# A change to a kernel

A Trainium2 kernel in Tile for eight cores. Each change is traced through the code before it is run; then its result is given, and at the end why.

## The inputs

From the reference program:

~~~python
D_MODEL = 1024
BATCH = 1
SEQ = 1024
DEPTH = 1
N_MIXERS = 2
N_HGRN = (DEPTH + N_MIXERS - 1) // N_MIXERS
N_CONV = DEPTH // N_MIXERS
HGRN_EXPAND = 128
HGRN_HEADS = D_MODEL // HGRN_EXPAND
HGRN_DK = HGRN_EXPAND
HGRN_FDIM = HGRN_HEADS * HGRN_DK
HGRN_DV = D_MODEL // HGRN_HEADS
HGRN_CHUNK = 64
CONV_WIDTH = 31
FFN_CONV_WIDTH = 3
D_FF = 2816
N_MOD = 6
EPS = 1e-6
kernel_name = "hybrid_hgrn2_conformer_convffn_adaln"
_drawn_inputs = setup_float32
def setup_float32(seed: int = 0) -> dict:
    key = jax.random.key(0)
    ks = jax.random.split(key, 24)
    D, F = D_MODEL, D_FF
    nrm = lambda k, shape, s: jax.random.normal(k, shape, jnp.float32) * s
    return {
        "x": nrm(ks[0], (BATCH, SEQ, D), 1.0),
        "c": nrm(ks[1], (BATCH, D), 1.0),
        "ada_w": nrm(ks[2], (DEPTH, D, N_MOD * D), 0.5 * D ** -0.5),
        "ada_b": nrm(ks[3], (DEPTH, N_MOD * D), 0.02),
        "pre_mix_g": 1.0 + nrm(ks[4], (DEPTH, D), 0.02),
        "post_mix_g": 1.0 + nrm(ks[5], (DEPTH, D), 0.02),
        "pre_ffn_g": 1.0 + nrm(ks[6], (DEPTH, D), 0.02),
        "post_ffn_g": 1.0 + nrm(ks[7], (DEPTH, D), 0.02),
        "hgrn_w_in": nrm(ks[8], (N_HGRN, D, 2 * HGRN_FDIM + 2 * D), D ** -0.5),
        "hgrn_lb_logits": nrm(ks[9], (DEPTH + 1, HGRN_FDIM), 1.0),
        "hgrn_gnorm_g": 1.0 + nrm(ks[10], (N_HGRN, HGRN_DV), 0.02),
        "hgrn_w_out": nrm(ks[11], (N_HGRN, D, D), D ** -0.5),
        "conv_w_in": nrm(ks[12], (N_CONV, D, 2 * D), D ** -0.5),
        "conv_b_in": nrm(ks[13], (N_CONV, 2 * D), 0.02),
        "conv_dw_w": nrm(ks[14], (N_CONV, CONV_WIDTH, D), CONV_WIDTH ** -0.5),
        "conv_dw_b": nrm(ks[15], (N_CONV, D), 0.02),
        "conv_ln_g": 1.0 + nrm(ks[16], (N_CONV, D), 0.02),
        "conv_ln_b": nrm(ks[17], (N_CONV, D), 0.02),
        "conv_w_out": nrm(ks[18], (N_CONV, D, D), D ** -0.5),
        "conv_b_out": nrm(ks[19], (N_CONV, D), 0.02),
        "ffn_w_up": nrm(ks[20], (DEPTH, D, 2 * F), D ** -0.5),
        "ffn_dw_w": nrm(ks[21], (DEPTH, FFN_CONV_WIDTH, 2 * F), FFN_CONV_WIDTH ** -0.5),
        "ffn_dw_b": nrm(ks[22], (DEPTH, 2 * F), 0.02),
        "ffn_w_down": nrm(ks[23], (DEPTH, F, D), F ** -0.5),
    }
def setup_float32(seed=0):
    import zlib
    import numpy as np
    out = dict(_drawn_inputs(seed))
    spreads = {}
    factors = {'pre_mix_g': 7.453,
     'post_mix_g': 8.0,
     'pre_ffn_g': 20.739,
     'post_ffn_g': 34.09,
     'hgrn_gnorm_g': 8.0,
     'ffn_dw_b': 21.505}
    for name, (base, spread) in spreads.items():
        noise = np.random.default_rng([zlib.crc32(name.encode()), seed]).standard_normal(out[name].shape)
        drawn = base * np.exp(spread * noise) if base else spread * noise
        out[name] = __import__('jax').numpy.asarray(drawn.astype(out[name].dtype))
    for name, factor in factors.items():
        out[name] = (out[name] * factor).astype(out[name].dtype)
    return out
def setup_inputs():
    return {k: jnp.asarray(v).astype(jnp.bfloat16) for k, v in setup_float32(0).items()}
~~~

## The kernel

This version passes the check below. Lines that stand in the diff are not repeated here, as marked.

~~~python
from concourse import mybir
import concourse.bass as bass
dt = mybir.dt
BF, F32 = dt.bfloat16, dt.float32
ACT = mybir.ActivationFunctionType
ALU = mybir.AluOpType
EPS = 1e-6
GROUP = [list(range(8))]
def input_shard_spec():
    return {}
def bc(ap, axis, n):
    ap = ap.unsqueeze(axis)
    shape = list(ap.shape)
    shape[axis] = n
    return ap.to_broadcast(shape)
def kernel(tc, ins, outs):
    nc = tc.nc
    v, s, g, t, sp = nc.vector, nc.scalar, nc.gpsimd, nc.tensor, nc.sync
    x = ins["x"][0]
    ada = ins["ada_w"][0]
    w_in = ins["hgrn_w_in"][0]
    wu_d = ins["ffn_w_up"][0]
    wd_d = ins["ffn_w_down"][0]
    out = outs[0][0]
    act = s.activation
    pid = sp.partition_id()
    pid_v = v.partition_id()
    P = tc.sbuf_pool(name="P", bufs=1)
    p = P.__enter__()
    PS = tc.psum_pool(name="PS", bufs=1)
    ps = PS.__enter__()
# ... lines 32 to 38 stand in the diff
                d.ins,
                dma_chain[-depth].ins.name,
                mybir.DependencyInfo(mybir.DependencyClass.Sync, mybir.DependencyReason.DATA),
# ... lines 42 to 79 stand in the diff
        sp.dma_start(
            out=w4[:, :, n, :],
            in_=w_in[:, bass.ds(pid * 128 + n * 1024, 128)].rearrange("(k p) c -> p k c", p=128),
# ... lines 83 to 190 stand in the diff
                junk = m.tile([128, 1024], BF, name="junk", bufs=2)
                if b == 0:
                    act(junk[:], xt[:, b, :], ACT.Square, accum_out=ssx[:, 2 * i + b : 2 * i + b + 1])
                else:
# ... lines 195 to 206 stand in the diff
                for b in range(4):
                    t.transpose(tp[:, kk, b * 128 : (b + 1) * 128], xns[b][:, (k0 + kk) * 128 : (k0 + kk + 1) * 128], ident[:])
            for kk in range(2):
# ... lines 210 to 300 stand in the diff
            bc(amask[:].bitcast(dt.uint16), 1, 4),
            at[:].rearrange("p m c j l -> p m (c j l)"),
        )
        kvs = []
        for half in range(2):
            kv = ps.tile([128, 4, 128], F32, name="kv", tag="kv", bufs=2)
            rows_ = slice(half * 64, half * 64 + 64)
            for b in range(4):
                t.matmul(kv[:, b, :], keT[rows_, b, :], vt[rows_, 4 * h + b, :], start=True, stop=True)
            kvs.append(kv)
        for q4 in range(2):
            gi = 2 * h + q4
            for c in range(4):
                cc_ = 4 * q4 + c
                kvc = kvs[cc_ % 2][:, cc_ // 2, :]
                cur = S32[gi][:, c, :]
                if gi == 0 and c == 0:
# ... lines 318 to 325 stand in the diff
                c = 8 * h + 2 * b + half
# ... lines 327 to 342 stand in the diff
            rso[:].rearrange("p (b l) -> p b l", l=128),
        )
        if h == 0:
# ... lines 346 to 361 stand in the diff
        for q in range(4):
            t.matmul(bp[:, q, :], bc(A3[:, hh * 4 + q], 1, 128), identf[:], start=True, stop=True)
        v.tensor_copy(Brow[:, hh * 512 : (hh + 1) * 512], bp[:].rearrange("p q c -> p (q c)"))
    xT = p.tile([128, 8, 130], BF, name="xT")
    xp = ps.tile([128, 8, 128], BF, name="xp", tag="tp", bufs=2)
    for k in range(8):
        t.transpose(xp[:, k, :], xo[:, k * 128 : (k + 1) * 128], ident[:])
    s.copy(xT[:, :, 2:130], xp[:])
    xhp = ps.tile([128, 8, 16], BF, name="xhp", tag="ms")
    for k in range(8):
        t.transpose(xhp[:, k, :], xh[:, k * 128 : (k + 1) * 128], ident[0:16, 0:16])
    xhs = p.tile([128, 8, 18], BF, name="xhs")
    v.memset(xhs[:, :, 0:2], 0.0)
    v.tensor_copy(xhs[:, :, 2:18], xhp[:])
    v.tensor_copy(xT[:, :, 0:2], xhs[:, :, bass.ds(pid_v * 2, 2)])
    hm = p.tile([128, 2], BF, name="hm")
    v.tensor_copy(hm[:], hmask[:, bass.ds(pid_v * 128, 2)])
    oR = p.tile([128, 8, 130], BF, name="oR")
    with tc.collective(replica_groups=GROUP, shared_outs=[oR[:]], sems=1, stream="a2a") as cc:
        (r_,) = cc.sems
        n = cc.remote_dma_broadcast_einops(oR[:], send[:], remote_sem=r_, rearrange="R p S f -> S p R f")
        cc.wait_inc(r_, n, acquire=[oR[:]])
    M.__exit__(None, None, None)
    PS.__exit__(None, None, None)
    L = tc.sbuf_pool(name="L", bufs=1, reuse_waits="tile")
    l = L.__enter__()
# ... lines 388 to 402 stand in the diff
            mm = 3 * q + i
# ... lines 404 to 482 stand in the diff
    L.__exit__(None, None, None)
    P.__exit__(None, None, None)
~~~

## The check

Each version is built for the chip and then run in the instruction-level simulator with its race detector on. The run must end, and the outputs must be finite and agree with the reference within bounds. A version can fail by a data race, a semaphore race, a deadlock, NaN or inf, wrong values, a read of memory that it has not written, or a refusal by the build. The simulator fills memory that was never written with NaN and refuses most reads of bytes that still belong to an earlier tile. Tile gives a tile its slot at its first write; tiles of one tag take their slots in the order in which the code first writes them, while other ready work may be reordered; a deadlock over slots is found when the kernel is built.

## Change 1, to the kernel above

~~~diff
--- before.py
+++ after.py
@@ -32,7 +32,7 @@
     M = tc.sbuf_pool(name="M", bufs=1)
     m = M.__enter__()
     dma_chain = []
-    def wload(dst, src, depth=3):
+    def wload(dst, src, depth=2):
         d = sp.dma_start(out=dst, in_=src)
         if len(dma_chain) >= depth:
             tc.add_manual_dep(
@@ -42,38 +42,34 @@
                 reason="throttle",
             )
         dma_chain.append(d)
-    crow = p.tile([8, 128], BF, name="crow")
-    sp.dma_start(out=crow[:], in_=ins["c"][0].rearrange("(k p) -> k p", p=128))
-    ada1 = m.tile([128, 8, 2, 128], BF, name="ada1")
-    for j in range(2):
-        sp.dma_start(
-            out=ada1[:, :, j, :],
-            in_=ada[:, bass.ds(pid * 128 + j * 1024, 128)].rearrange("(k p) c -> p k c", p=128),
+    def after(inst, prev):
+        tc.add_manual_dep(
+            inst.ins,
+            prev.ins.name,
+            mybir.DependencyInfo(mybir.DependencyClass.NoSync, mybir.DependencyReason.DATA),
+            reason="order",
         )
-    rowA = p.tile([128, 128], BF, name="rowA")
-    rowB = p.tile([128, 128], BF, name="rowB")
-    g.memset(rowA[:], 0.0)
-    g.memset(rowB[:], 0.0)
-    def rows(dst, lo, src):
+        return inst
+    NLE = "natural_log_exp_and_others"
+    tab0 = s.preload_act_table_set(NLE)
+    crow = p.tile([1, 128], BF, name="crow")
+    sp.dma_start(out=crow[:], in_=ins["c"][0][bass.ds(pid * 128, 128)].unsqueeze(0))
+    adaA = m.tile([128, 2048], BF, name="adaA")
+    sp.dma_start(out=adaA[:], in_=ada[bass.ds(pid * 128, 128), 0:2048])
+    adaB = m.tile([128, 4096], BF, name="adaB")
+    rowA = p.tile([112, 128], BF, name="rowA")
+    rowB = p.tile([88, 128], BF, name="rowB")
+    rowC = p.tile([59, 128], BF, name="rowC")
+    dww = ins["ffn_dw_w"][0]
+    def rows(dst, lo, src, eng):
         n = src.shape[0] // 128
-        s.dma_start(out=dst[lo : lo + n, :], in_=src.rearrange("(k p) -> k p", p=128))
-    a_rows = [(0, "pre_mix_g"), (8, "post_mix_g"), (16, "pre_ffn_g"), (24, "post_ffn_g"), (32, "ffn_dw_b")]
-    dww = ins["ffn_dw_w"][0]
-    sp.dma_start(
-        out=rowB[88:94, :],
-        in_=ins["ada_b"][0].rearrange("(j c) -> j c", c=1024)[:, bass.ds(pid * 128, 128)],
-    )
-    for lo, nm in a_rows:
-        rows(rowA, lo, ins[nm][0])
-    rows(rowA, 76, dww[2])
-    rows(rowA, 120, ins["hgrn_gnorm_g"][0])
-    sp.dma_start(out=rowA[121:123, :], in_=ins["hgrn_lb_logits"][:, bass.ds(pid * 128, 128)])
-    rows(rowB, 0, dww[0])
-    rows(rowB, 44, dww[1])
+        eng.dma_start(out=dst[lo : lo + n, :], in_=src.rearrange("(k p) -> k p", p=128))
+    rows(rowC, 0, ins["ada_b"][0], s)
+    rows(rowC, 48, ins["pre_mix_g"][0], s)
+    w4 = m.tile([128, 8, 4, 128], BF, name="w4")
     xb = []
-    w4 = m.tile([128, 8, 4, 128], BF, name="w4")
     def load_x(i):
-        xt = m.tile([128, 2, 1024], BF, name="xt", bufs=3)
+        xt = m.tile([128, 2, 1024], BF, name="xt", bufs=4)
         sp.dma_start(out=xt[:], in_=x[i * 256 : (i + 1) * 256, :].rearrange("(b p) d -> p b d", p=128))
         xb.append(xt)
     def load_w4(n):
@@ -83,108 +79,117 @@
         )
     load_x(0)
     load_x(1)
+    sp.dma_start(out=rowC[57:59, :], in_=ins["hgrn_lb_logits"][:, bass.ds(pid * 128, 128)])
     load_w4(1)
+    load_x(2)
+    load_x(3)
     load_w4(0)
     load_w4(2)
     load_w4(3)
-    load_x(2)
-    load_x(3)
-    ada2 = m.tile([128, 8, 4, 128], BF, name="ada2")
-    for j in range(4):
-        sp.dma_start(
-            out=ada2[:, :, j, :],
-            in_=ada[:, bass.ds(pid * 128 + (j + 2) * 1024, 128)].rearrange("(k p) c -> p k c", p=128),
-        )
+    sp.dma_start(out=adaB[:], in_=ada[bass.ds(pid * 128, 128), 2048:6144])
     xo = m.tile([128, 1024], BF, name="xo")
     sp.dma_start(out=xo[:], in_=x[bass.ds(pid * 128, 128), :])
+    hT = m.tile([128, 8, 1024], BF, name="hT")
+    ident = p.tile([128, 128], BF, name="ident")
+    v.memset(ident[:], 1.0)
+    g.affine_select(out=ident[:], in_=ident[:], pattern=[[-1, 128]], compare_op=ALU.is_equal, fill=0.0, base=0, channel_multiplier=1)
+    epst = p.tile([128, 1], F32, name="epst")
+    v.memset(epst[:], EPS)
+    rows(rowC, 56, ins["hgrn_gnorm_g"][0], g)
     xh = m.tile([16, 1024], BF, name="xh")
-    for b in range(8):
-        s.dma_start(out=xh[2 * b : 2 * b + 2, :], in_=x[b * 128 + 126 : b * 128 + 128, :])
+    g.dma_start(out=xh[:], in_=x.rearrange("(b t) d -> b t d", t=128)[:, 126:128, :])
+    rows(rowA, 0, ins["post_mix_g"][0], g)
+    rows(rowA, 8, ins["pre_ffn_g"][0], g)
+    rows(rowA, 16, ins["post_ffn_g"][0], g)
+    rows(rowA, 24, ins["ffn_dw_b"][0], g)
+    rows(rowA, 68, dww[2], g)
+    rows(rowB, 0, dww[0], g)
+    rows(rowB, 44, dww[1], g)
     wo = p.tile([128, 8, 1024], BF, name="wo", tag="wo")
     for k in range(0, 8, 2):
         wload(wo[:, k : k + 2, :], ins["hgrn_w_out"][0, k * 128 : (k + 2) * 128, :].rearrange("(k p) c -> p k c", p=128))
     wu0 = p.tile([128, 8, 2, 1408], BF, name="wu0")
-    for k in range(8):
-        for ab in range(2):
-            wload(wu0[:, k, ab, :], wu_d[k * 128 : (k + 1) * 128, ab * 2816 : ab * 2816 + 1408])
-    ident = p.tile([128, 128], BF, name="ident")
-    v.memset(ident[:], 1.0)
-    g.affine_select(out=ident[:], in_=ident[:], pattern=[[-1, 128]], compare_op=ALU.is_equal, fill=0.0, base=0, channel_multiplier=1)
-    identf = p.tile([128, 128], F32, name="identf")
-    v.tensor_copy(identf[:], ident[:])
-    ones = p.tile([128, 128], BF, name="ones")
-    v.memset(ones[:], 1.0)
-    amask = m.tile([128, 128], BF, name="amask")
-    v.memset(amask[:], 1.0)
-    g.affine_select(out=amask[:], in_=amask[:], pattern=[[1, 128]], compare_op=ALU.is_ge, fill=0.0, base=0, channel_multiplier=-1)
-    g.affine_select(out=amask[:, 64:128], in_=amask[:, 64:128], pattern=[[0, 64]], compare_op=ALU.is_ge, fill=0.0, base=-64, channel_multiplier=1)
-    smask = m.tile([128, 512], F32, name="smask")
-    g.memset(smask[:], 1.0)
-    g.memset(smask[:].rearrange("p (c l) -> p c l", l=64)[:, :, 0:1], 0.0)
-    hmask = p.tile([128, 1024], BF, name="hmask")
-    g.memset(hmask[:], 1.0)
-    g.memset(hmask[:, 0:2], 0.0)
-    epst = p.tile([128, 1], F32, name="epst")
-    v.memset(epst[:], EPS)
-    atm = [m.tile([128, 4, 128], BF, name=f"atm{h}") for h in range(2)]
-    kis = [[m.tile([128, 8, 64], BF, name=f"ki{h}_{i}") for i in range(1, 4)] for h in range(2)]
-    for h in range(2):
-        g.memset(atm[h][:], 0.0)
-        for i in range(2):
-            g.memset(kis[h][i][:], 0.0)
-    send = m.tile([128, 8, 130], BF, name="send")
-    g.memset(send[:, 0, 0:2], 0.0)
-    cps = ps.tile([128, 8], BF, name="cps", tag="ms")
-    t.transpose(cps[:], crow[:], ident[0:8, 0:8])
-    cT = p.tile([128, 8], F32, name="cT")
-    v.tensor_copy(cT[:], cps[:])
-    ce = p.tile([128, 8], F32, name="ce")
-    act(ce[:], cT[:], ACT.Exp, scale=-1.0)
+    CG = [(0, 256), (256, 512), (512, 768), (768, 1024), (1024, 1408)]
+    def load_wu(w, base):
+        for lo, hi in CG:
+            for ab in range(2):
+                c0_ = ab * 2816 + base
+                wload(w[:, :, ab, lo:hi], wu_d[:, c0_ + lo : c0_ + hi].rearrange("(k p) c -> p k c", p=128))
+    load_wu(wu0, 0)
+    one1 = p.tile([1, 1], BF, name="one1")
+    v.memset(one1[:], 1.0)
+    cps = ps.tile([128, 1], F32, name="cps", tag="ms")
+    t.matmul(cps[:], crow[:], one1[:], start=True, stop=True)
+    cT = p.tile([128, 2], F32, name="cT")
+    v.tensor_copy(cT[:, 0:1], cps[:])
+    v.tensor_scalar(cT[:, 1:2], cps[:], -80.0, None, ALU.max)
+    ce = p.tile([128, 1], F32, name="ce")
+    after(act(ce[:], cT[:, 1:2], ACT.Exp, scale=-1.0), tab0)
     v.tensor_scalar(ce[:], ce[:], 1.0, None, ALU.add)
     v.reciprocal(ce[:], ce[:])
-    cond = p.tile([128, 8], BF, name="cond")
-    v.tensor_mul(cond[:], cT[:], ce[:])
-    pA = p.tile([128, 128], F32, name="pA")
-    pB = p.tile([128, 128], F32, name="pB")
-    for src, dst in ((rowB, pB), (rowA, pA)):
-        tp = ps.tile([128, 128], BF, name="rps", tag="ms")
-        t.transpose(tp[:], src[:], ident[:])
-        v.tensor_copy(dst[:], tp[:])
+    cond = p.tile([128, 1], BF, name="cond")
+    v.tensor_mul(cond[:], cT[:, 0:1], ce[:])
+    pC = p.tile([128, 59], F32, name="pC")
     def matvec(adat, nj, off, name):
         mp = ps.tile([128, nj], F32, name=name + "ps", tag="ms")
         for j in range(nj):
-            for k in range(8):
-                t.matmul(mp[:, j : j + 1], adat[:, k, j, :], cond[:, k : k + 1], start=(k == 0), stop=(k == 7))
+            t.matmul(mp[:, j : j + 1], adat[:, j * 128 : (j + 1) * 128], cond[:], start=True, stop=True)
         mine = p.tile([128, nj], F32, name=name)
-        v.tensor_add(mine[:], mp[:], pB[:, 88 + off : 88 + off + nj])
+        v.tensor_copy(mine[:], mp[:])
         every = p.tile([128, 8, nj], F32, name=name + "e")
         with tc.collective(replica_groups=GROUP, shared_outs=[every[:]], sems=1, stream=name) as cc:
             (r,) = cc.sems
             n = cc.remote_dma_broadcast_einops(every[:], mine[:], remote_sem=r, repeat="R p f -> S p R f")
             cc.wait_inc(r, n, acquire=[every[:]])
-        return every
-    ev1 = matvec(ada1, 2, 0, "mod1")
+        mod = p.tile([128, nj], F32, name=name + "s")
+        v.tensor_reduce(mod[:], every[:].rearrange("p r j -> p j r"), mybir.AxisListType.X, ALU.add)
+        v.tensor_add(mod[:], mod[:], pC[:, off : off + nj])
+        return mod
+    mod1 = matvec(adaA, 16, 0, "mod1")
+    tpc = ps.tile([128, 59], BF, name="tpc", tag="ms")
+    t.transpose(tpc[:], rowC[:], ident[0:59, 0:59])
+    v.tensor_copy(pC[:], tpc[:])
     G1 = p.tile([128, 8], F32, name="G1")
-    sh1 = ev1[:, :, 0]
-    v.tensor_scalar(G1[:], ev1[:, :, 1], 1.0, None, ALU.add)
-    v.tensor_mul(G1[:], G1[:], pA[:, 0:8])
-    sh1c = p.tile([128, 8], F32, name="sh1c")
-    v.tensor_copy(sh1c[:], sh1)
+    v.scalar_tensor_tensor(G1[:], mod1[:, 8:16], 1.0, pC[:, 48:56], ALU.add, ALU.mult)
+    amask = m.tile([128, 128], BF, name="amask")
+    smask = m.tile([128, 512], F32, name="smask")
+    atm = [m.tile([128, 4, 128], BF, name=f"atm{h}") for h in range(2)]
+    kis = [[m.tile([128, 8, 64], BF, name=f"ki{h}_{i}") for i in range(1, 4)] for h in range(2)]
+    send = m.tile([128, 8, 130], BF, name="send")
+    g.memset(amask[:], 1.0)
+    g.affine_select(out=amask[:], in_=amask[:], pattern=[[1, 128]], compare_op=ALU.is_ge, fill=0.0, base=0, channel_multiplier=-1)
+    g.affine_select(out=amask[:, 64:128], in_=amask[:, 64:128], pattern=[[0, 64]], compare_op=ALU.is_ge, fill=0.0, base=-64, channel_multiplier=1)
+    g.memset(smask[:], 1.0)
+    g.memset(smask[:].rearrange("p (c l) -> p c l", l=64)[:, :, 0:1], 0.0)
+    for h in range(2):
+        g.memset(atm[h][:], 0.0)
+        for i in range(2):
+            g.memset(kis[h][i][:], 0.0)
+    g.memset(send[:, 0, 0:2], 0.0)
+    ones = p.tile([128, 128], BF, name="ones")
+    g.memset(ones[:], 1.0)
+    identf = p.tile([128, 128], F32, name="identf")
+    g.tensor_copy(identf[:], ident[:])
+    hmask = p.tile([128, 1024], BF, name="hmask")
+    g.memset(hmask[:], 1.0)
+    g.memset(hmask[:, 0:2], 0.0)
     lb = p.tile([128, 4], F32, name="lb")
-    v.tensor_sub(lb[:, 0:1], pA[:, 122:123], pA[:, 121:122])
+    v.tensor_sub(lb[:, 0:1], pC[:, 58:59], pC[:, 57:58])
+    v.tensor_scalar(lb[:, 0:1], lb[:, 0:1], 80.0, None, ALU.min)
     act(lb[:, 0:1], lb[:, 0:1], ACT.Exp)
     v.tensor_scalar(lb[:, 0:1], lb[:, 0:1], 1.0, None, ALU.add)
     v.reciprocal(lb[:, 0:1], lb[:, 0:1])
+    v.tensor_scalar(lb[:, 0:1], lb[:, 0:1], 4.54e-5, None, ALU.max)
     v.tensor_scalar(lb[:, 1:2], lb[:, 0:1], -0.5, 0.5, ALU.mult, ALU.add)
     v.tensor_scalar(lb[:, 2:3], lb[:, 0:1], 0.5, 0.5, ALU.mult, ALU.add)
     v.tensor_scalar(lb[:, 3:4], lb[:, 1:2], -1.0, None, ALU.mult)
     c1, c0, c1n = lb[:, 1:2], lb[:, 2:3], lb[:, 3:4]
-    gn = pA[:, 120:121]
-    hT = m.tile([128, 8, 1024], BF, name="hT")
+    gn = p.tile([128, 1], F32, name="gn")
+    v.tensor_scalar(gn[:], pC[:, 56:57], 0.25, None, ALU.mult)
     ssx = m.tile([128, 8], F32, name="ssx")
     rsx = m.tile([128, 8], F32, name="rsx")
+    lastexp = None
     for h in range(2):
-        xns = []
         for i in (2 * h, 2 * h + 1):
             xt = xb[i]
             for b in range(2):
@@ -195,12 +200,17 @@
                     v.scalar_tensor_tensor(
                         junk[:], xt[:, b, :], 1.0, xt[:, b, :], ALU.mult, ALU.mult, accum_out=ssx[:, 2 * i + b : 2 * i + b + 1]
                     )
-            c = slice(2 * i, 2 * i + 2)
-            act(rsx[:, c], ssx[:, c], ACT.Ln, bias=epst[:], scale=1.0 / 1024)
-            act(rsx[:, c], rsx[:, c], ACT.Exp, scale=-0.5)
+        c = slice(4 * h, 4 * h + 4)
+        lnx = act(rsx[:, c], ssx[:, c], ACT.Ln, bias=epst[:], scale=1.0 / 1024)
+        if h == 0:
+            after(lnx, tab0)
+        lastexp = act(rsx[:, c], rsx[:, c], ACT.Exp, scale=-0.5)
+    for h in range(2):
+        xns = []
+        for i in (2 * h, 2 * h + 1):
             for b in range(2):
-                v.tensor_scalar(xt[:, b, :], xt[:, b, :], rsx[:, 2 * i + b : 2 * i + b + 1], None, ALU.mult)
-                xns.append(xt[:, b, :])
+                v.tensor_scalar(xb[i][:, b, :], xb[i][:, b, :], rsx[:, 2 * i + b : 2 * i + b + 1], None, ALU.mult)
+                xns.append(xb[i][:, b, :])
         for k0 in range(0, 8, 2):
             tp = ps.tile([128, 2, 512], BF, name="tp", tag="tp", bufs=2)
             for kk in range(2):
@@ -210,91 +220,100 @@
                 k = k0 + kk
                 dst = hT[:, k, h * 512 : (h + 1) * 512]
                 if kk == 0:
-                    v.tensor_scalar(dst, tp[:, kk, :], G1[:, k : k + 1], sh1c[:, k : k + 1], ALU.mult, ALU.add)
+                    v.tensor_scalar(dst, tp[:, kk, :], G1[:, k : k + 1], mod1[:, k : k + 1], ALU.mult, ALU.add)
                 else:
-                    act(dst, tp[:, kk, :], ACT.Identity, scale=G1[:, k : k + 1], bias=sh1c[:, k : k + 1])
+                    act(dst, tp[:, kk, :], ACT.Identity, scale=G1[:, k : k + 1], bias=mod1[:, k : k + 1])
     vt = m.tile([128, 8, 128], BF, name="vt")
     S32 = [m.tile([128, 4, 128], F32, name=f"S32_{i}", bufs=1) for i in range(4)]
     S16 = [m.tile([128, 4, 128], BF, name=f"S16_{i}", bufs=1) for i in range(4)]
+    def proj(n, h):
+        pp = ps.tile([128, 512], F32, name="pj", tag="pj", bufs=2)
+        for k in range(8):
+            t.matmul(pp[:], w4[:, k, n, :], hT[:, k, h * 512 : (h + 1) * 512], start=(k == 0), stop=(k == 7))
+        return pp
+    def tl(name, dty=BF, shape=(128, 512)):
+        return m.tile(list(shape), dty, name=name, bufs=2)
+    th, lf, kk_, b_, e, qs, gs = [], [], [], [], [], [], []
     for h in range(2):
-        cols = slice(h * 512, (h + 1) * 512)
-        def proj(n):
-            pp = ps.tile([128, 512], F32, name="pj", tag="pj", bufs=2)
-            for k in range(8):
-                t.matmul(pp[:], w4[:, k, n, :], hT[:, k, cols], start=(k == 0), stop=(k == 7))
-            return pp
-        pf = proj(1)
-        th = m.tile([128, 512], F32, name="th", bufs=2)
-        act(th[:], pf[:], ACT.Tanh, scale=0.5)
-        pq = proj(0)
-        qs = m.tile([128, 512], BF, name="qs", bufs=2)
-        act(qs[:], pq[:], ACT.Silu)
-        pg = proj(3)
-        gs = m.tile([128, 512], BF, name="gs", bufs=2)
-        act(gs[:], pg[:], ACT.Silu)
+        pf = proj(1, h)
+        th.append(tl("th", F32))
+        a_ = act(th[h][:], pf[:], ACT.Tanh, scale=0.5)
+        if h == 0:
+            after(a_, lastexp)
+    tab1 = after(s.preload_act_table_set(NLE), a_)
+    for h in range(2):
+        lf.append(tl("lf", F32))
+        lnf = after(act(lf[h][:], th[h][:], ACT.Ln, scale=c1, bias=c0), tab1)
+    for h in range(2):
+        pq = proj(0, h)
+        thq = tl("thq", F32)
+        after(act(thq[:], pq[:], ACT.Tanh, scale=0.5), lnf)
+        qs.append(tl("qs"))
+        v.scalar_tensor_tensor(qs[h][:], thq[:], 1.0, pq[:], ALU.add, ALU.mult)
+    def vproj(h):
         pv = ps.tile([128, 4, 128], F32, name="pv", tag="pj", bufs=2)
         for b in range(4):
             for k in range(8):
                 t.matmul(pv[:, b, :], hT[:, k, h * 512 + b * 128 : h * 512 + (b + 1) * 128], w4[:, k, 2, :], start=(k == 0), stop=(k == 7))
-        v.tensor_copy(vt[:, 4 * h : 4 * h + 4, :], pv[:])
-        lf = m.tile([128, 512], F32, name="lf", bufs=2)
-        act(lf[:], th[:], ACT.Ln, scale=c1, bias=c0)
-        kk_ = m.tile([128, 512], BF, name="kk", bufs=2)
-        v.tensor_scalar(kk_[:], th[:], c1n, c1, ALU.mult, ALU.add)
-        b_ = m.tile([128, 512], F32, name="bcum", bufs=2)
-        v.tensor_tensor_scan(b_[:], smask[:], lf[:], 0.0, ALU.mult, ALU.add)
+        s.copy(vt[:, 4 * h : 4 * h + 4, :], pv[:])
+    lastg = []
+    def gproj(h):
+        pg = proj(3, h)
+        thg = tl("thq", F32)
+        lastg.append(after(act(thg[:], pg[:], ACT.Tanh, scale=0.5), lnf))
+        gs.append(tl("gs"))
+        v.scalar_tensor_tensor(gs[h][:], thg[:], 1.0, pg[:], ALU.add, ALU.mult)
+    qt, kt, kend, qi, E = [], [], [], [], []
+    offs = {1: 0, 2: 2, 3: 5}
+    def decay(h):
+        kk_.append(tl("kk"))
+        v.tensor_scalar(kk_[h][:], th[h][:], c1n, c1, ALU.mult, ALU.add)
+        b_ = tl("bcum", F32)
+        v.tensor_tensor_scan(b_[:], smask[:], lf[h][:], 0.0, ALU.mult, ALU.add)
         b4 = b_[:].rearrange("p (c j l) -> p c j l", j=4, l=16)
+        b16 = b_[:].rearrange("p (c l) -> p c l", l=16)
         r = b4[:, :, :, 7]
-        e = m.tile([128, 512], F32, name="e", bufs=2)
-        v.tensor_sub(
-            e[:].rearrange("p (c l) -> p c l", l=16),
-            b_[:].rearrange("p (c l) -> p c l", l=16),
-            bc(b_[:].rearrange("p (c l) -> p c l", l=16)[:, :, 7], 2, 16),
-        )
-        v.tensor_scalar(e[:], e[:], 80.0, -80.0, ALU.min, ALU.max)
-        qe = m.tile([128, 512], BF, name="qe", bufs=2)
-        ke_ = m.tile([128, 512], BF, name="ke", bufs=2)
+        e = tl("lf", F32)
+        v.tensor_sub(e[:].rearrange("p (c l) -> p c l", l=16), b16, bc(b16[:, :, 7], 2, 16))
+        X = tl("X", F32, (128, 8, 18))
+        for i in (1, 2, 3):
+            g.tensor_sub(X[:, :, offs[i] : offs[i] + i + 1], bc(r[:, :, i], 2, i + 1), r[:, :, 0 : i + 1])
+        g.tensor_copy(X[:, :, 9:13], r)
+        g.tensor_sub(X[:, :, 13:17], bc(b4[:, :, 3, 15], 2, 4), r)
+        g.tensor_copy(X[:, :, 17], b4[:, :, 3, 15])
+        qe, ke_ = tl("qe"), tl("ke")
+        act(ke_[:], e[:], ACT.Exp, scale=-1.0)
+        E.append(tl("E", F32, (128, 8, 18)))
+        act(E[h][:], X[:], ACT.Exp)
         act(qe[:], e[:], ACT.Exp)
-        act(ke_[:], e[:], ACT.Exp, scale=-1.0)
-        X = m.tile([128, 8, 18], F32, name="X", bufs=2)
-        off = 0
-        offs = {}
-        for i in (1, 2, 3):
-            v.tensor_sub(X[:, :, off : off + i + 1], bc(r[:, :, i], 2, i + 1), r[:, :, 0 : i + 1])
-            offs[i] = off
-            off += i + 1
-        v.tensor_copy(X[:, :, 9:13], r)
-        v.tensor_sub(X[:, :, 13:17], bc(b4[:, :, 3, 15], 2, 4), r)
-        v.tensor_copy(X[:, :, 17], b4[:, :, 3, 15])
-        E = m.tile([128, 8, 18], F32, name="E", bufs=2)
-        act(E[:], X[:], ACT.Exp)
-        qt = m.tile([128, 512], BF, name="qt", bufs=2)
-        kt = m.tile([128, 512], BF, name="kt", bufs=2)
-        v.tensor_mul(qt[:], qs[:], qe[:])
-        v.tensor_mul(kt[:], kk_[:], ke_[:])
-        kt4 = kt[:].rearrange("p (c j l) -> p c j l", j=4, l=16)
-        qt4 = qt[:].rearrange("p (c j l) -> p c j l", j=4, l=16)
-        kend = m.tile([128, 512], BF, name="kend", bufs=2)
-        qi = m.tile([128, 512], BF, name="qi", bufs=2)
-        for i in (1, 2, 3):
+        kt.append(tl("kt"))
+        v.tensor_mul(kt[h][:], kk_[h][:], ke_[:])
+        kt4 = kt[h][:].rearrange("p (c j l) -> p c j l", j=4, l=16)
+        kend.append(tl("kend"))
+        g.tensor_mul(kend[h][:].rearrange("p (c j l) -> p c j l", j=4, l=16), kt4, bc(E[h][:, :, 13:17], 3, 16))
+        qt.append(tl("qt"))
+        v.tensor_mul(qt[h][:], qs[h][:], qe[:])
+        qt4 = qt[h][:].rearrange("p (c j l) -> p c j l", j=4, l=16)
+        for i in (3, 2, 1):
             Ki = kis[h][i - 1]
-            v.tensor_mul(
+            (g if i == 1 else v).tensor_mul(
                 Ki[:].rearrange("p c (j l) -> p c j l", l=16)[:, :, 0 : i + 1, :],
                 kt4[:, :, 0 : i + 1, :],
-                bc(E[:, :, offs[i] : offs[i] + i + 1], 3, 16),
+                bc(E[h][:, :, offs[i] : offs[i] + i + 1], 3, 16),
             )
-        v.tensor_mul(kend[:].rearrange("p (c j l) -> p c j l", j=4, l=16), kt4, bc(E[:, :, 13:17], 3, 16))
-        v.tensor_mul(qi[:].rearrange("p (c j l) -> p c j l", j=4, l=16), qt4, bc(E[:, :, 9:13], 3, 16))
+        qi.append(tl("qi"))
+        g.tensor_mul(qi[h][:].rearrange("p (c j l) -> p c j l", j=4, l=16), qt4, bc(E[h][:, :, 9:13], 3, 16))
+    def scores(h):
         kp = ps.tile([128, 4, 128], BF, name="kp", tag="tp", bufs=2)
         for b in range(4):
-            t.transpose(kp[:, b, :], kend[:, b * 128 : (b + 1) * 128], ident[:])
-        keT = m.tile([128, 4, 128], BF, name="keT", bufs=2)
+            t.transpose(kp[:, b, :], kend[h][:, b * 128 : (b + 1) * 128], ident[:])
+        keT = tl("keT", BF, (128, 4, 128))
         s.copy(keT[:], kp[:])
         at = ps.tile([128, 4, 2, 4, 16], F32, name="at", tag="ao")
-        qt5 = qt[:].rearrange("p (m c j l) -> p m c j l", c=2, j=4, l=16)
+        qt5 = qt[h][:].rearrange("p (m c j l) -> p m c j l", c=2, j=4, l=16)
         for b in range(4):
             for i in range(4):
-                lhs = kt[:, b * 128 : (b + 1) * 128] if i == 0 else kis[h][i - 1][:, 2 * b : 2 * b + 2, :].rearrange("p c l -> p (c l)")
+                lhs = kt[h][:, b * 128 : (b + 1) * 128] if i == 0 else kis[h][i - 1][:, 2 * b : 2 * b + 2, :].rearrange("p c l -> p (c l)")
                 t.matmul(at[:, b, :, i, :], lhs, qt5[:, b, :, i, :], start=True, stop=True)
         v.copy_predicated(
             atm[h][:],
@@ -318,8 +337,9 @@
                     v.tensor_copy(cur, kvc)
                 else:
                     prev = S32[gi][:, c - 1, :] if c else S32[gi - 1][:, 3, :]
-                    v.scalar_tensor_tensor(cur, prev, E[:, cc_, 17:18], kvc, ALU.mult, ALU.add)
+                    v.scalar_tensor_tensor(cur, prev, E[h][:, cc_, 17:18], kvc, ALU.mult, ALU.add)
             s.copy(S16[gi][:], S32[gi][:])
+    def outputs(h):
         op = ps.tile([128, 512], F32, name="op", tag="ao")
         for b in range(4):
             for half in range(2):
@@ -327,16 +347,17 @@
                 o_ = op[:, b * 128 + half * 64 : b * 128 + half * 64 + 64]
                 t.matmul(o_, vt[:, 4 * h + b, :], atm[h][:, b, half * 64 : half * 64 + 64], start=True, stop=(c == 0))
                 if c:
-                    t.matmul(o_, S16[(c - 1) // 4][:, (c - 1) % 4, :], qi[:, (2 * b + half) * 64 : (2 * b + half) * 64 + 64], start=False, stop=True)
-        osq = m.tile([128, 512], BF, name="osq", bufs=2)
+                    t.matmul(o_, S16[(c - 1) // 4][:, (c - 1) % 4, :], qi[h][:, (2 * b + half) * 64 : (2 * b + half) * 64 + 64], start=False, stop=True)
+        osq = tl("osq")
         act(osq[:], op[:], ACT.Square)
-        og = m.tile([128, 512], F32, name="og", bufs=2)
-        v.scalar_tensor_tensor(og[:], op[:], gn, gs[:], ALU.mult, ALU.mult)
+        og = tl("thq", F32)
+        v.scalar_tensor_tensor(og[:], op[:], gn[:], gs[h][:], ALU.mult, ALU.mult)
         sso = ps.tile([128, 512], F32, name="sso", tag="pj", bufs=2)
         t.matmul(sso[:], ones[:], osq[:], start=True, stop=True)
-        rso = m.tile([128, 512], F32, name="rso", bufs=2)
-        act(rso[:], sso[:], ACT.Ln, bias=epst[:], scale=1.0 / 128)
-        act(rso[:], rso[:], ACT.Exp, scale=-0.5)
+        rso = tl("th", F32)
+        a = act(rso[:], sso[:], ACT.Ln, bias=epst[:], scale=1.0 / 512)
+        after(a, tab2)
+        a = act(rso[:], rso[:], ACT.Exp, scale=-0.5)
         v.tensor_mul(
             send[:, 4 * h : 4 * h + 4, 2:130],
             og[:].rearrange("p (b l) -> p b l", l=128),
@@ -346,16 +367,31 @@
             v.tensor_copy(send[:, 1:5, 0:2], send[:, 0:4, 128:130])
         else:
             v.tensor_copy(send[:, 5:8, 0:2], send[:, 4:7, 128:130])
-    ev2 = matvec(ada2, 4, 2, "mod2")
+    decay(0)
+    vproj(0)
+    scores(0)
+    decay(1)
+    vproj(1)
+    gproj(0)
+    gproj(1)
+    tab2 = after(s.preload_act_table_set(NLE), lastg[1])
+    outputs(0)
+    scores(1)
+    outputs(1)
+    mod2 = matvec(adaB, 32, 16, "mod2")
+    pA = p.tile([128, 112], F32, name="pA")
+    pB = p.tile([128, 88], F32, name="pB")
+    for src, dst, n in ((rowA, pA, 112), (rowB, pB, 88)):
+        tp = ps.tile([128, 112], BF, name="rps", tag="ms")
+        t.transpose(tp[:, 0:n], src[:], ident[0:n, 0:n])
+        v.tensor_copy(dst[:], tp[:, 0:n])
     A1 = p.tile([128, 8], F32, name="A1")
-    v.tensor_mul(A1[:], ev2[:, :, 0], pA[:, 8:16])
+    v.tensor_mul(A1[:], mod2[:, 0:8], pA[:, 0:8])
     A2 = p.tile([128, 8], F32, name="A2")
-    v.tensor_scalar(A2[:], ev2[:, :, 2], 1.0, None, ALU.add)
-    v.tensor_mul(A2[:], A2[:], pA[:, 16:24])
-    sh2 = p.tile([128, 8], F32, name="sh2")
-    v.tensor_copy(sh2[:], ev2[:, :, 1])
+    v.scalar_tensor_tensor(A2[:], mod2[:, 16:24], 1.0, pA[:, 8:16], ALU.add, ALU.mult)
+    sh2 = mod2[:, 8:16]
     A3 = p.tile([128, 8], F32, name="A3")
-    v.tensor_mul(A3[:], ev2[:, :, 3], pA[:, 24:32])
+    v.tensor_mul(A3[:], mod2[:, 24:32], pA[:, 16:24])
     Brow = p.tile([128, 1024], F32, name="Brow")
     for hh in range(2):
         bp = ps.tile([128, 4, 128], F32, name="bp", tag="ms")
@@ -388,15 +424,13 @@
     PS2 = tc.psum_pool(name="PS2", bufs=1, reuse_waits="tile")
     ps = PS2.__enter__()
     wu1 = l.tile([128, 8, 2, 1408], BF, name="wu1")
-    for k in range(8):
-        for ab in range(2):
-            wload(wu1[:, k, ab, :], wu_d[k * 128 : (k + 1) * 128, ab * 2816 + 1408 : ab * 2816 + 2816])
+    load_wu(wu1, 1408)
     wd = l.tile([128, 22, 1024], BF, name="wd")
     for k in range(0, 22, 2):
         wload(wd[:, k : k + 2, :], wd_d[k * 128 : (k + 2) * 128, :].rearrange("(k p) c -> p k c", p=128))
     nb = [3, 3, 2]
     ysq = l.tile([128, 8, 130], BF, name="ysq")
-    yt = []
+    u = l.tile([128, 8, 130], BF, name="u")
     for q in range(3):
         yp = ps.tile([128, 3, 130], F32, name="yp", tag="yp", bufs=3)
         for i in range(nb[q]):
@@ -404,79 +438,85 @@
             for hh in range(8):
                 t.matmul(yp[:, i, :], wo[:, hh, mm * 128 : (mm + 1) * 128], oR[:, hh, :], start=(hh == 0), stop=(hh == 7))
         act(ysq[:, 3 * q : 3 * q + nb[q], :], yp[:, 0 : nb[q], :], ACT.Square)
-        yt.append(yp)
+        for i in range(nb[q]):
+            mm = 3 * q + i
+            v.tensor_scalar(u[:, mm, :], yp[:, i, :], A1[:, mm : mm + 1], None, ALU.mult)
     def colnorm(sq, name):
         sp_ = ps.tile([128, 130], F32, name=name + "p", tag="nrm")
         for k in range(8):
             t.matmul(sp_[:], ones[:], sq[:, k, :], start=(k == 0), stop=(k == 7))
         rs = l.tile([128, 130], F32, name=name)
         act(rs[:], sp_[:], ACT.Ln, bias=epst[:], scale=1.0 / 1024)
-        act(rs[:], rs[:], ACT.Exp, scale=-0.5)
-        return rs
-    every = p.tile([128, 2, 8, 512], BF, name="every", tag="wo")
-    rs1 = colnorm(ysq, "rs1")
-    x1 = l.tile([128, 8, 130], F32, name="x1")
-    for mm in range(8):
-        v.scalar_tensor_tensor(x1[:, mm, :], yt[mm // 3][:, mm % 3, :], A1[:, mm : mm + 1], rs1[:], ALU.mult, ALU.mult)
-    v.tensor_add(x1[:], x1[:], xT[:])
+        rsb = l.tile([128, 130], BF, name=name + "b")
+        a = act(rsb[:], rs[:], ACT.Exp, scale=-0.5)
+        return rsb, a
+    every = p.tile([128, 4, 8, 256], BF, name="every", tag="wo")
+    rs1, _ = colnorm(ysq, "rs1")
+    x1 = l.tile([128, 8, 130], BF, name="x1")
     xsq = l.tile([128, 8, 130], BF, name="xsq")
-    act(xsq[:], x1[:], ACT.Square)
-    rs2 = colnorm(xsq, "rs2")
-    z = l.tile([128, 8, 130], F32, name="z")
-    v.tensor_mul(z[:], x1[:], bc(rs2[:], 1, 8))
+    for hh in range(2):
+        q = slice(4 * hh, 4 * hh + 4)
+        v.tensor_mul(u[:, q, :], u[:, q, :], bc(rs1[:], 1, 4))
+        v.tensor_add(x1[:, q, :], u[:, q, :], xT[:, q, :])
+        act(xsq[:, q, :], x1[:, q, :], ACT.Square)
+    rs2, lexp = colnorm(xsq, "rs2")
+    tab3 = after(s.preload_act_table_set("silu_and_others"), lexp)
+    z = l.tile([128, 8, 130], BF, name="z")
     h2 = l.tile([128, 8, 130], BF, name="h2")
-    for k in range(8):
-        if k % 3 == 2:
-            act(h2[:, k, :], z[:, k, :], ACT.Identity, scale=A2[:, k : k + 1], bias=sh2[:, k : k + 1])
-        else:
+    for hh in range(2):
+        q = slice(4 * hh, 4 * hh + 4)
+        v.tensor_mul(z[:, q, :], x1[:, q, :], bc(rs2[:], 1, 4))
+        for k in range(4 * hh, 4 * hh + 4):
             v.tensor_scalar(h2[:, k, :], z[:, k, :], A2[:, k : k + 1], sh2[:, k : k + 1], ALU.mult, ALU.add)
-    v.tensor_mul(h2[:, :, 0:2], h2[:, :, 0:2], bc(hm[:], 1, 8))
+        v.tensor_mul(h2[:, q, 0:2], h2[:, q, 0:2], bc(hm[:], 1, 4))
     gt = l.tile([128, 22, 128], BF, name="gt")
     for i in range(22):
         wu, ii = (wu0, i) if i < 11 else (wu1, i - 11)
-        up = ps.tile([128, 2, 130], F32, name="up", tag="up", bufs=2)
+        up = ps.tile([128, 2, 130], F32, name="up", tag="up", bufs=4)
         for ab in range(2):
             for k in range(8):
                 t.matmul(up[:, ab, :], wu[:, k, ab, ii * 128 : (ii + 1) * 128], h2[:, k, :], start=(k == 0), stop=(k == 7))
         cv = l.tile([128, 2, 128], F32, name="cv", bufs=4)
         for ab in range(2):
             ch = i + 22 * ab
-            act(cv[:, ab, :], up[:, ab, 2:130], ACT.Identity, scale=pA[:, 76 + ch : 77 + ch], bias=pA[:, 32 + ch : 33 + ch])
+            act(cv[:, ab, :], up[:, ab, 2:130], ACT.Identity, scale=pA[:, 68 + ch : 69 + ch], bias=pA[:, 24 + ch : 25 + ch])
             v.scalar_tensor_tensor(cv[:, ab, :], up[:, ab, 1:129], pB[:, 44 + ch : 45 + ch], cv[:, ab, :], ALU.mult, ALU.add)
             v.scalar_tensor_tensor(cv[:, ab, :], up[:, ab, 0:128], pB[:, ch : ch + 1], cv[:, ab, :], ALU.mult, ALU.add)
         sa = l.tile([128, 128], F32, name="sa", bufs=4)
-        act(sa[:], cv[:, 0, :], ACT.Silu)
+        lsilu = after(act(sa[:], cv[:, 0, :], ACT.Silu), tab3)
         g.tensor_mul(gt[:, i, :], sa[:], cv[:, 1, :])
-    x1t = l.tile([128, 8, 128], F32, name="x1t")
-    for hh in range(2):
-        xtp = ps.tile([128, 4, 128], F32, name="xtp", tag="yp", bufs=3)
-        for q in range(4):
-            t.transpose(xtp[:, q, :], x1[:, hh * 4 + q, 2:130], identf[:])
-        s.copy(x1t[:, hh * 4 : hh * 4 + 4, :], xtp[:])
-    y2 = [ps.tile([128, 512], F32, name=f"y2_{n}") for n in range(2)]
-    for f in range(22):
-        for n in range(2):
-            t.matmul(y2[n][:], gt[:, f, :], wd[:, f, n * 512 : (n + 1) * 512], start=(f == 0), stop=(f == 21))
+    tab4 = after(s.preload_act_table_set(NLE), lsilu)
+    x1t = l.tile([128, 8, 128], BF, name="x1t")
+    xtp = ps.tile([128, 8, 128], BF, name="xtp", tag="yp", bufs=3)
+    for q in range(8):
+        t.transpose(xtp[:, q, :], x1[:, q, 2:130], ident[:])
+    v.tensor_copy(x1t[:], xtp[:])
     ss3 = l.tile([128, 2], F32, name="ss3")
+    yb = l.tile([128, 2, 512], F32, name="yb")
     for n in range(2):
+        y2 = ps.tile([128, 512], F32, name="y2", tag="yp", bufs=3)
+        for f in range(22):
+            t.matmul(y2[:], gt[:, f, :], wd[:, f, n * 512 : (n + 1) * 512], start=(f == 0), stop=(f == 21))
         jk = l.tile([128, 512], BF, name="jk", bufs=2)
-        act(jk[:], y2[n][:], ACT.Square, accum_out=ss3[:, n : n + 1])
+        act(jk[:], y2[:], ACT.Square, accum_out=ss3[:, n : n + 1])
+        v.tensor_mul(yb[:, n, :], y2[:], Brow[:, n * 512 : (n + 1) * 512])
     v.tensor_add(ss3[:, 0:1], ss3[:, 0:1], ss3[:, 1:2])
-    act(ss3[:, 0:1], ss3[:, 0:1], ACT.Ln, bias=epst[:], scale=1.0 / 1024)
+    after(act(ss3[:, 0:1], ss3[:, 0:1], ACT.Ln, bias=epst[:], scale=1.0 / 1024), tab4)
     act(ss3[:, 0:1], ss3[:, 0:1], ACT.Exp, scale=-0.5)
-    fin = l.tile([128, 2, 512], BF, name="fin")
-    with tc.collective(replica_groups=GROUP, shared_outs=[every[:]], sems=2, stream="fin") as cc:
+    fin = l.tile([128, 4, 256], BF, name="fin")
+    x1f = x1t[:].rearrange("p k c -> p (k c)")
+    ybf = yb[:].rearrange("p k c -> p (k c)")
+    with tc.collective(replica_groups=GROUP, shared_outs=[every[:]], sems=4, stream="fin") as cc:
         incs = []
-        for n in range(2):
-            f1 = l.tile([128, 512], F32, name="f1", bufs=2)
-            v.scalar_tensor_tensor(f1[:], y2[n][:], ss3[:, 0:1], Brow[:, n * 512 : (n + 1) * 512], ALU.mult, ALU.mult)
-            v.tensor_add(fin[:, n, :], f1[:], x1t[:].rearrange("p k c -> p (k c)")[:, n * 512 : (n + 1) * 512])
+        for n in range(4):
+            c = slice(n * 256, (n + 1) * 256)
+            v.scalar_tensor_tensor(fin[:, n, :], ybf[:, c], ss3[:, 0:1], x1f[:, c], ALU.mult, ALU.add)
             incs.append(cc.remote_dma_broadcast_einops(every[:, n], fin[:, n, :], remote_sem=cc.sems[n], repeat="R p f -> S p R f"))
-        for n in range(2):
+        for n in range(4):
             cc.wait_inc(cc.sems[n], incs[n], acquire=[every[:, n]])
-    for n in range(2):
+    for n in range(4):
         sp.dma_start(
-            out=out[:, n * 512 : (n + 1) * 512].rearrange("(r p) f -> p r f", p=128),
+            out=out[:, n * 256 : (n + 1) * 256].rearrange("(r p) f -> p r f", p=128),
             in_=every[:, n],
         )
     PS2.__exit__(None, None, None)
~~~

### Trace

1. The diff, in order.
 - `wload`: `depth` 3 → 2.
 - Head of `M`: `after` adds NoSync edges; `tab0` preload; `crow` `[1,128]`; `adaA` `[128,2048]`, `adaB` `[128,4096]` by row slice; `rowA/rowB/rowC` of 112/88/59 rows.
 - Loads: `xt` bufs 3 → 4; new queues; `load_wu` by column groups.
 - Conditioning: `cps` `[128,1]`, `cond` `[128,1]`, `pC` `[128,59]`; `matvec` sends partial sums, reduces them and adds `pC`.
 - Constants move to GpSimd; `lb` clamps; `gn` times 0.25.
 - Norm statistics split from scaling; mixer split into `proj`, `vproj`, `gproj`, `decay`, `scores`, `outputs`; Silu through Tanh; tags `lf`, `th`, `thq` reused.
 - `mod2`, then `pA`, `pB` (tag `ms`), `A1`–`A3`.
 - FFN: `u`, bf16 `x1`/`z`, `up` bufs 4, `y2` on tag `yp`, `yb`, `fin` in four pieces with `sems=4`, `every` `[128,4,8,256]` on tag `wo`.

2. `depth=2`: trip 0 and 1 add no edge, trip 2 depends on `dma_chain[-2]`, trip 0. Each edge points backwards, so no cycle arises.

3. Row tiles. `rowC`: `ada_b` has 6144/128 = 48 rows (0–47), `pre_mix_g` 48–55, `hgrn_gnorm_g` 56, logits 57–58: 59 rows, all written. `rowA`: 0–7, 8–15, 16–23, 24–67 (44 rows of `ffn_dw_b`), 68–111: 112. `rowB`: 0–43, 44–87: 88. The removed zero memsets are not needed, because every row is loaded.

4. Conditioning vector. `t.matmul(cps[:], crow[:], one1[:])` contracts one partition and gives the 128 local elements of c as a column in PSUM. `cond` is c/(1+exp(-c)). `matvec` then takes `adat[:, j*128:(j+1)*128]` as the stationary operand: j = 0, 7, 15 give columns 0:128, 896:1024, 1920:2048 of `adaA`. Each is a single matmul with `start=True`; the skill's PSUM page says `first_mm` clears bits and not data, so earlier columns of `mp` survive. Summing `every` over r gives the full matrix-vector product. The arithmetic is sound.

5. Who writes `pC` before its first read? `pC = p.tile([128, 59], F32, name="pC")` only names the tile. In `matvec` the line `v.tensor_add(mod[:], mod[:], pC[:, off : off + nj])` reads it. The call `mod1 = matvec(adaA, 16, 0, "mod1")` executes that line with `off`=0, `nj`=16, so it reads `pC[:, 0:16]`. Only after the call come `t.transpose(tpc[:], rowC[:], ident[0:59, 0:59])` and `v.tensor_copy(pC[:], tpc[:])`. No earlier printed line writes `pC`. The body between definition and call, from `mp` to the return, does not write it either, and `pC` is defined inside the hunk, so no left-out line between them can hold a writer.

6. Could the scheduler put the copy before the add? Dependencies are recorded instruction by instruction as traced. The add is traced first, so the pair is a write after a read and the copy is ordered behind the add. Reordering of ready work cannot reverse that. Moreover, Tile gives `pC` its slot at its first write, which is the later copy, so the read refers to a tile that has no slot or no written bytes. This is a read of never-written memory on every schedule. For `mod2`, by contrast, `pC` is long written.

7. Space, since pools grow. `P`, padded to 32 bytes per tile: `wo` 16384, `wu0` 45056, `xT` and `oR` 4160, `Brow` 4096, `hmask` 2048, small tiles about 5700: about 77,440. `M`: `adaA`, `adaB`, `w4`, `xt`, `xo`, `hT`, `xh` 57,344; masks, `atm`, `kis`, `send`, `junk`, `vt`, `S32`, `S16` 31,008; `th`, `lf`, `thq`, `bcum` 16,384; `X`, `E` 2304; eleven bf16 pairs 22,528; sums 64: about 129,632. Total about 207,070 of about 212,800 usable. It fits, on the printed tiles.

8. PSUM. `PS`: `ms` 1, `tp` 2, `pj` 2, `ao` 1, `kv` 2 = 8 banks. `PS2`: `yp` 3, `nrm` 1, `up` 4 = 8 banks. Both fit exactly.

9. Slots of reused tags. `th`: `th0`, `th1`, `rso0`, `rso1`; `rso0` needs the last reader of `th0`, which is `kk_` in `decay(0)`, traced before `outputs(0)`. `lf`: `e` of h=0 needs `lf[0]` free, and its last reader is the scan just above. `thq`: `thg` takes the slots after `qs`, and `og` after `gs`. `ao`: at0, op0, at1, op1 in trace order, each evacuated before the next. Does `after(..., tab2)` close a loop? `tab2` follows `lastg[1]`, traced before `outputs(0)`. No cycle appears.

10. Mixer values. `qs` and `gs` are twice silu, so `op` is twice o and `osq` four times; `scale=1.0/512` restores the mean over 128, and 0.25 in `gn` cancels the two factors of two. `lb` at least 4.54e-5 bounds each log step near -10, so eight steps within a 16-block reach about -80 and exp(80) stays finite in fp32. The dropped clamp is covered.

11. Engines. GpSimd's new operands in `decay` are all in SBUF. `v.scalar_tensor_tensor(qs..., thq, 1.0, pq...)` has one PSUM input, within the Trainium skill's limit of one.

12. Tail. Output pieces n = 0, 1, 3 use columns 0:256, 256:512, 768:1024, with one semaphore per piece, and `yb` is 1024 wide. `wo` and `every` are both 16,384 bytes per partition. `x1t` takes eight bf16 transposes in one 2 KiB bank. No fault closes there.

13. Weighing. The one certain fault is the first `matvec` call's read of `pC[:, 0:16]` ahead of its only writer. It is met early, before the mixer, and holds on every schedule. If the read were let through, its NaN would enter `mod1` and spread, but the read of unwritten memory comes first. The forecast is a failure as a read of memory never written.

Verdict before the run: it reads memory that it has not written, or goes out of bounds (chance of passing: 4 in 100).

### Result

The version read memory that it had not written, or went out of bounds.

~~~text
concourse.bass_interp.WorkerFailure: Worker process crashed during simulation: 2 (exit code 1), 3 (exit code 1), 4 (exit code 1), 5 (exit code 1), 7 (exit code 1)
Worker 2 raised RuntimeError: Attempt to read data for sbuf tensor pC_180 (id: 28) accessed memory that's uninitialized
(The other workers' errors are in this exception's `raised`, and on stderr.)
~~~

## Trying a fix

Step 5 of the trace found this: worker 2's uninitialized `pC_180` is `pC`, whose columns 0:16 `mod1` adds ahead of `v.tensor_copy(pC[:], tpc[:])`. A repair must trace that writer before the `mod1` call. The `mod2` call already follows it, so no second place needs mending.

~~~diff
--- before.py
+++ after.py
@@ -131,4 +131,7 @@
     v.tensor_mul(cond[:], cT[:, 0:1], ce[:])
     pC = p.tile([128, 59], F32, name="pC")
+    tpc = ps.tile([128, 59], BF, name="tpc", tag="ms")
+    t.transpose(tpc[:], rowC[:], ident[0:59, 0:59])
+    v.tensor_copy(pC[:], tpc[:])
     def matvec(adat, nj, off, name):
         mp = ps.tile([128, nj], F32, name=name + "ps", tag="ms")
@@ -147,7 +150,4 @@
         return mod
     mod1 = matvec(adaA, 16, 0, "mod1")
-    tpc = ps.tile([128, 59], BF, name="tpc", tag="ms")
-    t.transpose(tpc[:], rowC[:], ident[0:59, 0:59])
-    v.tensor_copy(pC[:], tpc[:])
     G1 = p.tile([128, 8], F32, name="G1")
     v.scalar_tensor_tensor(G1[:], mod1[:, 8:16], 1.0, pC[:, 48:56], ALU.add, ALU.mult)
~~~

All 59 rows of `rowC` and `ident` are written above the new place, so `pC` is whole before `matvec` adds it. Tag `ms` now serves `cps`, `tpc`, then the `mod1` sums; each is copied out before the next, so its one slot suffices and no space total moves. The remaining risk is a fault the early stop hid, such as error from the bf16 `x1` and `rs1`, or a race in the four-piece tail. The count of readers and writers favours a pass. Chance of passing: 86 in 100.

The patched version passed the check.

The pass confirms the cause, and the patch cures it: the add now depends on the copy. The tries say a repair "must trace that writer before the `mod1` call"; the bias add could instead follow the copy, outside `matvec`. With one `ms` slot, the `mod1` sums now wait for `tpc`, and so for all `rowC` loads. The patched version was not run on a chip.

## Why change 1 failed

Tile records dependencies in traced order, so a tile's first writer has to be traced before its first reader; the code and the message bear this out. Before the change the helper read `pB`, which the loop over `rowB` and `rowA` had filled above the `matvec` call. A chip would be harmed too (not run): the add would take whatever bytes SBUF held in place of the `ada_b` rows, and `mod1` feeds `G1` and `hT`.

The trace in hindsight. Steps 5 and 6 decided it, and both hold.

The numbers of step 7 for `M` hold on a recount. `adaA` 4,096, `adaB` 8,192, `w4` 8,192, `xt` 16,384, `xo` 2,048, `hT` 16,384 and `xh` 2,048 make 57,344. The eleven bf16 pairs are `qs`, `gs`, `kk`, `qe`, `ke`, `kt`, `kend`, `qt`, `qi`, `keT` and `osq`: 22 × 1,024 = 22,528. With 31,008, 16,384, 2,304 and 64 the sum is 129,632.

The pass of the patched version settles the doubts over space, PSUM banks and slot cycles for the build.

To carry over. When a change makes a helper read a different outer tile, check at each call of that helper that the bytes it reads have been written above the call, or in the helper ahead of the read, and that the tile is not merely declared.
